# A change to a kernel

A Trainium2 kernel in raw Bass. Each change is traced through the code before it is run; then its result is given, and at the end why.

## The inputs

From the reference program:

~~~python
D_MODEL = 1024
BATCH = 1
SEQ = 1024
DEPTH = 1
DEC_BATCH = 8
DEC_SEQ = 1
PAST_LEN = 4096
PAGE_SIZE = 128
HEAD_DIM = 64
D_ATTN = D_MODEL // 2
N_HEADS = D_ATTN // HEAD_DIM
D_CONV = D_MODEL - D_ATTN
CONV_WIDTH = 3
WIN_KEYS = 128
DILATIONS = (1, 4, 16)
MAX_WINDOW = WIN_KEYS * max(DILATIONS)
N_GROUPS = 4
EXPERTS_PER_GROUP = 8
N_EXPERTS = N_GROUPS * EXPERTS_PER_GROUP
TOP_K = 2
D_EXPERT = D_MODEL // 2
MOE_BLOCK = 128
EPS = 1e-6
NEG = -1e30
kernel_name = 'hymba_dilated_shortconv_hmoe_step'
_drawn_inputs = setup_inputs
def setup_inputs(seed: int = 0) -> dict:
    key = jax.random.key(seed)
    ks = jax.random.split(key, 20)
    w_buf = min(MAX_WINDOW, PAST_LEN)
    def nrm(k, shape, scale):
        return jax.random.normal(k, shape, jnp.float32) * scale
    def gain(k, shape):
        return 1.0 + 0.01 * jax.random.normal(k, shape, jnp.float32)
    return {
        'x_prompt': nrm(ks[0], (BATCH, SEQ, D_MODEL), 1.0),
        'x_sample': nrm(ks[1], (DEC_BATCH, DEC_SEQ, D_MODEL), 1.0),
        'cache_k': nrm(ks[2], (DEPTH, DEC_BATCH, w_buf, N_HEADS, HEAD_DIM), 1.0),
        'cache_v': nrm(ks[3], (DEPTH, DEC_BATCH, w_buf, N_HEADS, HEAD_DIM), 1.0),
        'state_conv': nrm(ks[4], (DEPTH, DEC_BATCH, CONV_WIDTH - 1, D_CONV), 1.0),
        'norm_mix': gain(ks[5], (DEPTH, D_MODEL)),
        'w_in': nrm(ks[6], (DEPTH, D_MODEL, 3 * D_ATTN + 3 * D_CONV), D_MODEL ** -0.5),
        'conv_w': nrm(ks[7], (DEPTH, CONV_WIDTH, D_CONV), CONV_WIDTH ** -0.5),
        'norm_out_attn': gain(ks[8], (DEPTH, D_ATTN)),
        'norm_out_conv': gain(ks[9], (DEPTH, D_CONV)),
        'w_out': nrm(ks[10], (DEPTH, D_MODEL, D_MODEL), D_MODEL ** -0.5),
        'norm_ffn': gain(ks[11], (DEPTH, D_MODEL)),
        'w_router_group': nrm(ks[12], (DEPTH, D_MODEL, N_GROUPS), D_MODEL ** -0.5),
        'b_router_group': nrm(ks[13], (DEPTH, N_GROUPS), 0.01),
        'w_router_expert': nrm(ks[14], (DEPTH, D_MODEL, N_EXPERTS), D_MODEL ** -0.5),
        'b_router_expert': nrm(ks[15], (DEPTH, N_EXPERTS), 0.01),
        'w_gate': nrm(ks[16], (DEPTH, N_EXPERTS, D_MODEL, D_EXPERT), D_MODEL ** -0.5),
        'w_up': nrm(ks[17], (DEPTH, N_EXPERTS, D_MODEL, D_EXPERT), D_MODEL ** -0.5),
        'w_down': nrm(ks[18], (DEPTH, N_EXPERTS, D_EXPERT, D_MODEL), D_EXPERT ** -0.5),
        'norm_final': gain(ks[19], (D_MODEL,)),
    }
def setup_inputs(seed=0):
    import zlib
    import numpy as np
    out = dict(_drawn_inputs(seed))
    spreads = {}
    factors = {'norm_mix': 2.959,
     'norm_out_attn': 4.3,
     'norm_out_conv': 4.614,
     'norm_ffn': 3.223,
     'b_router_group': 8.0,
     'b_router_expert': 4.92,
     'norm_final': 5.648}
    for name, (base, spread) in spreads.items():
        noise = np.random.default_rng([zlib.crc32(name.encode()), seed]).standard_normal(out[name].shape)
        drawn = base * np.exp(spread * noise) if base else spread * noise
        out[name] = __import__('jax').numpy.asarray(drawn.astype(out[name].dtype))
    for name, factor in factors.items():
        out[name] = (out[name] * factor).astype(out[name].dtype)
    return out
~~~

## The kernel

This version passes the check below. Parts that the changes do not touch are left out, as marked.

~~~python
from contextlib import ExitStack
import numpy as np
import concourse.bass as bass
from concourse import mybir
F32 = mybir.dt.float32
F32R = mybir.dt.float32r
I32 = mybir.dt.int32
ALU = mybir.AluOpType
ACT = mybir.ActivationFunctionType
X = mybir.AxisListType.X
P = 128
D = 1024
KD = D // P
SEQ = 1024
NS = 8
NTOK = SEQ + NS
NT = SEQ // P + 1
NQ = SEQ // P
H = 8
DH = 64
DA = H * DH
MA = DA // P
# ... lines 23 to 38 left out
def rows(t):
    return P if t < NQ else NS
def constants():
# ... lines 42 to 51 left out
    smask = np.full((NS, NS, H), NEG, np.float32)
    smask[np.arange(NS), np.arange(NS)] = np.log(len(DIL))
    return const, amask, smask.reshape(NS, NS * H)
def program(nc, a):
    with ExitStack() as ctx:
# ... lines 57 to 80 left out
        srow = keep("srow", [3, DA])[0:NS]
        stat = keep("stat", [96])
        gates = keep("gates", [2, NT])
        gidx = keep("gidx", [NBLK], I32)[0:SLOTS]
        sidx = keep("sidx", [NBLK], I32)[0:SLOTS]
        oexp = keep("oexp", [OVER + 1], I32)
        gi_s = keep("gi_s", [1], I32)[0:SLOTS]
        si_s = keep("si_s", [1], I32)[0:SLOTS]
        ident, ramp = cst[:, 0:P], cst[:, P:2 * P]
        before, ones = cst[:, 2 * P:3 * P], cst[:, 3 * P:4 * P]
        tokv = cst[:, 4 * P:4 * P + NT]
        destv = cst[:, 4 * P + NT:4 * P + 2 * NT]
# ... lines 93 to 106 stand in the diff
        kT = pack("kT", [MA, NTOK])
        v = pack("v", [NQ, DA])
        pack = Pack(WEI, QT)
        h_hi = pack("h_hi", [KD, NTOK], F32R)
        h_lo = pack("h_lo", [KD, NTOK], F32R)
        w_raw = [pack(f"w_raw{s}", [KD, P]) for s in range(3)]
        w_hi = [pack(f"w_hi{s}", [KD, P], F32R) for s in range(2)]
        w_lo = [pack(f"w_lo{s}", [KD, P], F32R) for s in range(2)]
        own = pack("own", [DA])[0:NS]
        own_sum = pack("own_sum", [H])[0:NS]
        qT = at("qT", QT, [MA, NTOK])
        cT = at("cT", CT, [MA, NTOK])
        kn = at("kn", CT, [NQ, DA])
        pack = Pack(MISC, END)
# ... lines 121 to 123 left out
        z = pack("z", [NTOK])
        vT = [pack("vT0", [NTOK]), at("vT1", cc_at, [NTOK])]
        kv = pack("kv", [2, len(DIL) * DA])
        sscore = pack("sscore", [len(DIL) + 1, NS * H])
        sprob = pack("sprob", [3 * P + NS])[0:64]
        sprobT = pack("sprobT", [len(DIL) + 1, NS * H])
        ssm = pack("ssm", [NS * H])[0:NS]
        pack = Pack(WEI, WOUT)
# ... lines 132 to 138 stand in the diff
        xres = at("xres", XRES, [NT, D])
        pack = Pack(WEI + 16384, WOUT)
        a_hi = [pack(f"a_hi{s}", [2 * MA, P], F32R) for s in range(2)]
        a_lo = [pack(f"a_lo{s}", [2 * MA, P], F32R) for s in range(2)]
        pack = Pack(MISC, END)
        sq = [pack(f"sq{s}", [2 * MA, P]) for s in range(2)]
        sqs = [pack(f"sq_sum{s}", [2, P]) for s in range(2)]
        h2 = [pack(f"h2_{s}", [D]) for s in range(2)]
        h2T = [pack(f"h2T{s}", [KD, P]) for s in range(2)]
        gffn = pack("gffn", [D])
# ... lines 149 to 157 left out
        r_le, r_eq8, r_oh, r_le2 = (rt(f"rl{i}", [NT, EPG]) for i in range(4))
# ... lines 159 to 171 left out
        wd = [at(f"w_down{s}", WEI + WSLOT * s + 32768, [DE // P, D]) for s in range(2)]
        wd_lo = [at(f"w_down_lo{s}", WEI + WSLOT * s + 32768, [DE // P, D], F32R) for s in range(2)]
        wd_hi = at("w_down_hi", WEI + WSLOT * 2 + 32768, [DE // P, D], F32R)
        pack = Pack(TMP, END)
        xg = pack("x_rows", [D])[0:SLOTS]
# ... lines 177 to 181 left out
        ysb = pack("y_rows", [D])[0:SLOTS]
        NY, NO = 4, 3
        pack = Pack(WEI, QT)
        yt = [pack(f"y_tile{s}", [2, D]) for s in range(NY)]
        ot = [pack(f"out_tile{s}", [D]) for s in range(NO)]
        gfin = pack("gfin", [D])
        fjunk = pack("fjunk", [D])
        psum = ctx.enter_context(nc.psum_tensor("psum", [P, 8 * 512], F32))
        def bank(b, n=1):
            return psum[:, 512 * b:512 * (b + n)]
        h2_d = nc.dram_tensor("h2_rows", [NTOK, D], F32, kind="Internal").ap()
        y_d = nc.dram_tensor("y_rows", [2 * NTOK, D], F32, kind="Internal").ap()
# ... lines 194 to 210 left out
        group_done = sem("group_done")
# ... lines 212 to 235 left out
        an_ready = sem("an_ready")
        aT_ready = sem("aT_ready")
        aT_copied = sem("aT_copied")
# ... lines 239 to 301 left out
        column = {"q": 0, "k": DA, "v": 2 * DA, "b": 3 * DA, "c": 3 * DA + 512, "u": 3 * DA + 1024}
# ... lines 303 to 306 left out
        for kind, m in tiles[1:]:
# ... lines 308 to 310 left out
                    groups += [("vn", m - 1, j) for j in range(3)]
            if (kind, m) == ("k", 0):
                groups += [("rows", 0, 0)]
            if (kind, m) == ("v", 0):
                groups += [("rows", 1, 0)]
            if (kind, m) == ("v", MA - 1):
                groups += [("kn", i, 0) for i in range(NQ)] + [("vn", MA - 1, j) for j in range(3)]
        number = {g: i for i, g in enumerate(groups)}
# ... lines 319 to 325 stand in the diff
            e, n = taker[g]
            eng.wait_ge(act_emptied if e == "act" else dve_emptied, n)
        def group_psum(g):
            return bank(g % 4)
        SCORE_AT = 5
        TURN_AT = SCORE_AT + NS
        VALUES_AT = len(tiles) - 6
# ... lines 333 to 339 stand in the diff
        def _(sp):
            def load_win(t):
                kind, m = tiles[t]
                c = column[kind] + m * P
                if t >= 3:
                    sp.wait_ge(w_ready, t - 2)
                sp.dma_start(w_raw[t % 3], a["w_in"][:, c:c + P].rearrange("(k p) n -> p k n", p=P)
                             ).then_inc(win_in[t % 3], 16)
            def load_x(t):
                if t >= NXT:
                    sp.wait_ge(xn_ready, t - NXT + 1)
                src = a["x_prompt"][t * P:(t + 1) * P, :] if t < NQ else a["x_sample"]
                sp.dma_start(xt[t % NXT][0:rows(t), :], src).then_inc(x_in[t], 16)
# ... lines 353 to 365 left out
            for t in range(3, len(tiles)):
                load_win(t)
                if tiles[t] == ("b", 1):
                    for m in range(MA):
                        for j in range(3):
                            wait_emptied(sp, number["vn", m, j])
                    for i in range(2):
                        wait_emptied(sp, number["rows", i, 0])
                    for i in range(NQ):
                        wait_emptied(sp, number["kn", i, 0])
# ... lines 376 to 379 left out
            sp.wait_ge(group_done, len(groups))
# ... lines 381 to 394 left out
            sp.wait_ge(pv_done, NSTEP)
            for t in range(NT):
                src = a["x_prompt"][t * P:(t + 1) * P, :] if t < NQ else a["x_sample"]
                sp.dma_start(xres[0:rows(t), t, :], src).then_inc(xres_in[t], 16)
            sp.wait_ge(aT_ready, NQ)
# ... lines 400 to 417 left out
            sp.wait_ge(aT_copied, NQ)
# ... lines 419 to 423 left out
            def refill(e, s, sd):
                sp.wait_ge(first.gate_done, e - 2)
                sp.dma_start(wg[s], a["w_gate_flat"][bass.ds(e * D, D), :].rearrange("(k p) n -> p k n", p=P)
                             ).then_inc(first.gate_in[s], 16)
                sp.wait_ge(first.up_done, e - 2)
                sp.dma_start(wu[s], a["w_up_flat"][bass.ds(e * D, D), :].rearrange("(k p) n -> p k n", p=P)
# ... lines 430 to 439 left out
            with sp.If(more > 0):
                with sp.Fori(0, more, 1) as o:
                    e = sp.value_load(oexp[0:1, bass.ds(o, 1)], min_val=0, max_val=NE - 1)
                    sp.wait_ge(first.y_done, o + NE)
                    sp.dma_start(wg[0], a["w_gate_flat"][bass.ds(e * D, D), :].rearrange("(k p) n -> p k n", p=P)
                                 ).then_inc(further.gate_in[0], 16)
                    sp.dma_start(wu[0], a["w_up_flat"][bass.ds(e * D, D), :].rearrange("(k p) n -> p k n", p=P)
# ... lines 447 to 460 left out
            for t in range(NT):
# ... lines 462 to 464 left out
                dst = a["y_prompt"][P * t:P * (t + 1), :] if t < NQ else a["y_sample"]
# ... lines 466 to 471 left out
        def _(pe):
            mm = nc.tensor.matmul
            pe.wait_ge(const_in, 16)
            def proj(g):
                kind, i, n = groups[g]
                if g >= 4:
                    wait_emptied(pe, g - 4)
                ps = group_psum(g)
                if kind == "x":
                    w = rows(i)
# ... lines 482 to 488 stand in the diff
                        wait_emptied(pe, number["q" if i == 0 else "k", m, 2])
                    for m in range(MA):
                        ins = nc.tensor.transpose(ps[0:NS, m * P:(m + 1) * P],
                                                  (qT if i == 0 else kT)[:, m, SEQ:NTOK], ident)
                elif kind == "vn":
                    for c in range(3):
                        wait_emptied(pe, number["v", i, c])
                    for c in range(4 if n < 2 else 1):
                        t = 4 * n + c
                        w = rows(t)
                        ins = nc.tensor.transpose(ps[0:w, c * P:(c + 1) * P], vT[i % 2][:, t * P:t * P + w], ident)
                elif kind == "kn":
                    for m in range(MA):
                        ins = nc.tensor.transpose(ps[:, m * P:(m + 1) * P], kT[:, m, i * P:(i + 1) * P], ident)
                else:
# ... lines 504 to 506 left out
                    if t == 0:
                        for x in range(3 * n, 3 * n + 3):
                            for h in range(2):
                                wait_emptied(pe, number["x", x, h])
                    cols = slice(n * TC, (n + 1) * TC)
                    wh, wl = w_hi[t % 2], w_lo[t % 2]
                    for k in range(KD):
                        mm(ps[:, 0:TC], wh[:, k, :], h_hi[:, k, cols], start=(k == 0), stop=False)
                        mm(ps[:, 0:TC], wh[:, k, :], h_lo[:, k, cols], start=False, stop=False)
                        ins = mm(ps[:, 0:TC], wl[:, k, :], h_hi[:, k, cols], start=False, stop=(k == KD - 1))
                ins.then_inc(group_done, 1)
            def query_all_partitions(b):
                if b == 0:
                    wait_emptied(pe, number["rows", 0, 0])
                if b >= 2:
                    pe.wait_ge(scored, b - 1)
                mm(bank(4 + b % 2), ident[0:NS, b:b + 1].broadcast_to([NS, P]), srow[:, 0, :],
                   start=True, stop=True).then_inc(qb_ready, 1)
            def sample_scores_turned():
                pe.wait_ge(scored, NS + 1)
                ps = bank(6)[0:64, :]
                for r in range(3):
                    nc.tensor.transpose(ps[:, r * P:(r + 1) * P], sscore[:, r, :], ident)
                nc.tensor.transpose(ps[:, 3 * P:3 * P + NS], sscore[0:NS, 3, :], ident[0:NS, 0:NS]
                                    ).then_inc(sT_ready, 1)
            def sample_probs_turned():
                pe.wait_ge(sp_ready, 1)
                ps = bank(7)
                for r in range(3):
                    nc.tensor.transpose(ps[:, r * 64:(r + 1) * 64], sprob[:, r * P:(r + 1) * P], ident[0:64, 0:64])
                nc.tensor.transpose(ps[0:NS, 192:256], sprob[:, 3 * P:3 * P + NS], ident[0:64, 0:64]
                                    ).then_inc(spT_ready, 1)
            def sample_values(b):
# ... lines 540 to 547 left out
                for r in range(3):
                    for m in range(MA):
                        ins = mm(out[:, m, b * H:(b + 1) * H], kv[:, n % 2, r * DA + m * P:r * DA + (m + 1) * P],
                                 sprobT[:, r, b * H:(b + 1) * H], start=False, stop=(r == 2),
# ... lines 552 to 556 left out
            for g, (kind, i, n) in enumerate(groups):
                proj(g)
                if n < 2 or (kind, i) not in tiles:
                    continue
                t = tiles.index((kind, i))
                if SCORE_AT <= t < SCORE_AT + NS:
                    query_all_partitions(t - SCORE_AT)
                if t == TURN_AT:
                    sample_scores_turned()
                if t == TURN_AT + 4:
                    sample_probs_turned()
# ... lines 568 to 574 stand in the diff
                ps = bank(2 * (n % 2), 2)
                width = (i + 1) * P
                for at in range(0, width, 512):
                    w = min(512, width - at)
                    ins = mm(ps[:, at:at + w], qT[lo:lo + DH, m, i * P:(i + 1) * P], kT[lo:lo + DH, m, at:at + w],
                             start=True, stop=True)
                ins.then_inc(s_ready, 1)
            def pT_wait(n):
                if n % 3 == 0:
                    pe.wait_ge(pT_dve, n // 3 + 1)
# ... lines 585 to 591 stand in the diff
                ps = bank(4, 2)
                for j in range(i + 1):
# ... lines 594 to 627 stand in the diff
                    pe.wait_ge(wo_ready, KD)
                pe.wait_ge(sq_summed, t + 1)
                if t:
                    pe.wait_ge(std_ac_ready, t)
                for c in range(2):
                    ins = mm(bank(6)[0:w, 2 * t + c:2 * t + c + 1], sqs[t % 2][:, c, 0:w], ones[:, 0:1],
                             start=True, stop=True)
                ins.then_inc(ssq_ready, 1)
                pe.wait_ge(a_ready, t + 1)
                for half in range(2):
                    for c in range(2):
                        g = 4 * t + 2 * half + c
                        if g >= 4:
                            pe.wait_ge(o_used, g - 3)
                        out = bank(2 * half + c)[0:w, :]
                        cols = slice(half * 512, (half + 1) * 512)
                        for m in range(c * MA, (c + 1) * MA):
                            first_m, last_m = m == c * MA, m == (c + 1) * MA - 1
                            hi, lo = a_hi[t % 2][:, m, :], a_lo[t % 2][:, m, :]
                            if w < P:
                                out = bank(2 * half + c)
# ... lines 649 to 652 left out
            def route(t):
# ... lines 654 to 657 left out
                for half in range(2):
                    if t >= 1:
                        pe.wait_ge(h2T_copied, 2 * t)
                    for c in range(4):
                        k = 4 * half + c
                        ins = nc.tensor.transpose(bank(4 + half)[:, c * w:(c + 1) * w],
                                                  h2[t % 2][0:w, k * P:(k + 1) * P], ident[0:w, 0:w])
# ... lines 665 to 682 left out
            mm(bank(0)[:, NT * NE:(NT + 1) * NE], ones, r_sum[:, NQ, :], start=True, stop=False)
            mm(bank(0)[:, NT * NE:(NT + 1) * NE], ones[0:NS, :], r_hot[0:NS, NQ, :], start=False, stop=True
# ... lines 685 to 691 left out
            def turn_rows(f):
                for k in range(KD):
                    ins = nc.tensor.transpose(bank(4 + k // 4)[:, (k % 4) * SLOTS:(k % 4 + 1) * SLOTS],
                                              xg[:, k * P:(k + 1) * P], ident[0:SLOTS, 0:SLOTS])
# ... lines 696 to 703 left out
            def down(f, s, b):
                pe.wait_ge(f.down_split, b + 1)
                for half in range(2):
                    cols = slice(half * 512, (half + 1) * 512)
                    out = bank(2 + half)[0:SLOTS, :]
                    for m in range(DE // P):
                        if half == 0 and m % 2 == 0:
# ... lines 711 to 713 left out
                    if half == 0:
# ... lines 715 to 758 left out
        def unload_group(eng, copy, g):
            kind, i, n = groups[g]
            ps = group_psum(g)
            if kind == "k":
                return copy(kT[:, i, n * TC:(n + 1) * TC], ps[:, 0:TC])
            if kind == "rows":
                return copy(srow[:, i, :], ps[0:NS, :])
            if kind == "v":
                return copy(vT[i % 2][:, n * TC:(n + 1) * TC], ps[:, 0:TC])
            if kind == "vn":
                cols = slice(i * P, (i + 1) * P)
                if n == 2:
                    return copy(srow[:, 2, cols], ps[0:NS, 0:P])
                return copy(v[:, 4 * n:4 * n + 4, cols], ps[:, :].rearrange("p (t c) -> p t c", t=4))
            if kind == "kn":
                return copy(kn[:, i, :], ps[:, :])
        @block.scalar
        def _(act):
            steps = [0]
            def step(ins):
                steps[0] += 1
                ins.then_inc(act_step, 1)
                act.wait_ge(act_step, steps[0])
            def square_sum(t):
                w = rows(t)
                act.wait_ge(x_in[t], 16)
                step(nc.scalar.activation(junk[0:w, :], xt[t % NXT][0:w, :], ACT.Square, accum_out=ssq_x[0:w, t:t + 1]))
                nc.scalar.activation(std_x[0:w, t:t + 1], ssq_x[0:w, t:t + 1], ACT.Sqrt, bias=eps[0:w, :],
                                     scale=1.0 / D).then_inc(std_ready, 1)
            def upper_weights(t):
                act.wait_ge(win_in[t % 3], 16 * (t // 3 + 1))
                if t >= 2:
                    kind, m = tiles[t - 2]
# ... lines 792 to 799 stand in the diff
                    upper_weights(tiles.index((kind, i)) + 1)
                if kind == "x":
                    w = rows(i)
                    act.wait_ge(group_done, g + 1)
# ... lines 804 to 811 stand in the diff
                        ins = nc.scalar.mul(qT[:, i, n * TC:(n + 1) * TC], group_psum(g)[:, 0:TC], DH ** -0.5)
                    elif kind == "c":
                        if i >= 1:
                            wait_emptied(act, number["u", i - 1, n])
                        else:
                            act.wait_ge(group_done, number["vn", MA - 1, 2] + 1)
                        ins = nc.scalar.copy(cc[:, n * TC:(n + 1) * TC], group_psum(g)[:, 0:TC])
                    else:
                        if kind == "v" and i >= 2:
                            act.wait_ge(group_done, number["vn", i - 2, 2] + 1)
# ... lines 822 to 824 left out
                    continue
                if tiles.index((kind, i)) == TURN_AT + 2:
                    act.wait_ge(smax_ready, 1)
                    nc.scalar.activation(sprob, bank(6)[0:64, 0:3 * P + NS], ACT.Exp, bias=sneg,
                                         accum_out=sl).then_inc(sexp_ready, 1)
                if tiles.index((kind, i)) == TURN_AT + 4:
                    act.wait_ge(spT_ready, 1)
                    nc.scalar.copy(sprobT[0:NS, 3, :], bank(7)[0:NS, 192:256])
# ... lines 833 to 867 stand in the diff
                w = rows(t)
                if t == 0:
                    act.wait_ge(wo_ready, KD)
                    act.wait_ge(pT_ready, NSTEP)
                    act.wait_ge(pv_done, NSTEP)
                if t >= 2:
                    act.wait_ge(o_ready, 4 * (t - 1))
                    act.wait_ge(sq_summed, t - 1)
# ... lines 876 to 880 left out
            def roots(t):
# ... lines 882 to 885 left out
                nc.scalar.activation(std_ac[0:w, :], bank(6)[0:w, 2 * t:2 * t + 2], ACT.Sqrt, bias=eps[0:w, :],
                                     scale=1.0 / DA).then_inc(std_ac_ready, 1)
            def root_ffn(t):
# ... lines 889 to 895 left out
                nc.scalar.activation(std_f[0:w, c:c + 1], ssq_f[0:w, c:c + 1], ACT.Sqrt, bias=eps[0:w, :],
                                     scale=1.0 / D).then_inc(std_f_ready, 1)
            def copy_h2T(t):
                w = rows(t)
                for half in range(2):
                    act.wait_ge(h2T_ready, 2 * t + half + 1)
                    if t >= 2:
                        act.wait_ge(lg_ready, t - 1)
                    nc.scalar.copy(h2T[t % 2][:, 4 * half:4 * half + 4, 0:w],
                                   bank(4 + half)[:, 0:4 * w].rearrange("p (k t) -> p k t", k=4)
# ... lines 906 to 958 left out
            for t in range(NT):
# ... lines 960 to 965 left out
                nc.scalar.activation(std_f[0:w, c:c + 1], ssq_f[0:w, c:c + 1], ACT.Sqrt, bias=eps[0:w, :],
                                     scale=1.0 / D).then_inc(fin_std, 1)
        @block.vector
        def _(dve):
            vec = nc.vector
            steps = [0]
            def step(ins):
                steps[0] += 1
                ins.then_inc(dve_step, 1)
                dve.wait_ge(dve_step, steps[0])
            def normalise(t):
# ... lines 977 to 985 stand in the diff
                vec.tensor_tensor(w_lo[t % 2], w_raw[t % 3], w_hi[t % 2].bitcast(F32), ALU.subtract
                                  ).then_inc(w_ready, 1)
            def sample_scores(b):
                dve.wait_ge(kv_in[b % 2], 48 * (b // 2 + 1))
                dve.wait_ge(qb_ready, b + 1)
                q = bank(4 + b % 2)
                for r in range(3):
                    keys = kv[:, b % 2, r * DA:(r + 1) * DA]
                    step(vec.tensor_tensor(keys, keys, q, ALU.mult))
                    ins = vec.tensor_reduce(sscore[:, r, b * H:(b + 1) * H], keys.rearrange("p (h d) -> p h d", h=H),
                                            X, ALU.add)
                ins.then_inc(scored, 1)
            def own_scores():
                dve.wait_ge(small_in, 16 * 4)
                step(vec.tensor_tensor(own, srow[:, 1, :], srow[:, 0, :], ALU.mult))
                step(vec.tensor_reduce(own_sum, own.rearrange("p (h d) -> p h d", h=H), X, ALU.add))
                vec.tensor_tensor(sscore[0:NS, 3, :].rearrange("p (b h) -> p b h", b=NS),
                                  ssm.rearrange("p (b h) -> p b h", b=NS),
                                  own_sum.unsqueeze(1).broadcast_to([NS, NS, H]), ALU.add).then_inc(scored, 1)
            def conv(m):
                step(vec.tensor_scalar(z[:, 0:SEQ], u[:, 0:SEQ], cw[:, m, 0:1], None, ALU.mult))
                for j in (1, 2):
                    step(vec.scalar_tensor_tensor(out=z[:, 0:SEQ], in0=u[:, j:j + SEQ], scalar=cw[:, m, j:j + 1],
                                                  in1=z[:, 0:SEQ], op0=ALU.mult, op1=ALU.add))
                zs = z[:, SEQ:NTOK]
                step(vec.tensor_scalar(zs, cstate[:, m, 0, :], cw[:, m, 0:1], None, ALU.mult))
                for j in (1, 2):
                    src = cstate[:, m, 1, :] if j == 1 else u[:, SEQ + 2:NTOK + 2]
                    step(vec.scalar_tensor_tensor(out=zs, in0=src, scalar=cw[:, m, j:j + 1], in1=zs,
                                                  op0=ALU.mult, op1=ALU.add))
# ... lines 1016 to 1023 stand in the diff
                    lower_weights(tiles.index((kind, i)) + 1)
                if taker[g][0] == "dve":
                    dve.wait_ge(group_done, g + 1)
                    ps = group_psum(g)
                    if kind == "x":
                        w = rows(i)
                        dve.wait_ge(h_hi_ready, 2 * i + n + 1)
                        there = slice(i * P, i * P + w)
                        ins = vec.tensor_tensor(h_lo[:, 4 * n:4 * n + 4, there],
                                                ps[:, 0:4 * w].rearrange("p (k t) -> p k t", k=4),
                                                h_hi[:, 4 * n:4 * n + 4, there].bitcast(F32), ALU.subtract)
                    elif kind == "q":
                        ins = vec.tensor_scalar(qT[:, i, n * TC:(n + 1) * TC], ps[:, 0:TC], DH ** -0.5, None, ALU.mult)
                    elif kind == "u":
                        if i == 0 and n == 0:
                            step(vec.memset(u[:, 0:2], 0.0))
                        wait_emptied(dve, number["c", i, n])
                        ins = vec.tensor_tensor(u[:, 2 + n * TC:2 + (n + 1) * TC], ps[:, 0:TC],
                                                cc[:, n * TC:(n + 1) * TC], ALU.mult)
                    elif kind == "b":
                        if i == 0 and n == 0:
                            dve.wait_ge(kn_out, 16)
                        ins = vec.tensor_tensor(cT[:, i, n * TC:(n + 1) * TC], ps[:, 0:TC],
                                                z[:, n * TC:(n + 1) * TC], ALU.mult)
                    else:
                        if kind == "v" and i >= 2:
# ... lines 1050 to 1057 stand in the diff
                if kind == "u":
                    if i == 0:
                        dve.wait_ge(small_in, 16 * 4)
                    dve.wait_ge(dve_emptied, taker[g][1])
                    conv(i)
                if SCORE_AT <= t < SCORE_AT + NS:
                    sample_scores(t - SCORE_AT)
                if t == SCORE_AT + NS - 1:
                    own_scores()
                if t == TURN_AT + 1:
                    dve.wait_ge(sT_ready, 1)
                    step(vec.tensor_reduce(smx, bank(6)[0:64, 0:3 * P + NS], X, ALU.max))
                    vec.tensor_scalar(sneg, smx, -1.0, None, ALU.mult).then_inc(smax_ready, 1)
                if t == TURN_AT + 3:
                    dve.wait_ge(sexp_ready, 1)
                    step(vec.reciprocal(srl, sl))
                    vec.tensor_scalar(sprob, sprob, srl, None, ALU.mult).then_inc(sp_ready, 1)
            dve.wait_ge(spv_ready, 1)
            out = bank(4).rearrange("p (m b h) -> p m b h", m=8, b=NS)
            for m in range(MA):
                for e in range(2):
                    part = slice(e * DH, (e + 1) * DH)
                    ins = vec.tensor_copy(qT[part, m, SEQ:NTOK], out[part, m, :, 2 * m + e])
            ins.then_inc(s_attn, 1)
            def mask(n):
                i = n // H
                w = (i + 1) * P
                if n == 0:
                    dve.wait_ge(mask_in, 16)
                dve.wait_ge(s_ready, n + 1)
                if n >= 3:
                    dve.wait_ge(pT_ready, n - 2)
                c = n % 3
                step(vec.tensor_tensor_reduce(sm[c][:, 0:w], bank(2 * (n % 2), 2)[:, 0:w], amask[:, SEQ - w:SEQ],
# ... lines 1092 to 1119 stand in the diff
                    divide(n - 3)
                if 2 <= n < NSTEP + 2 and (n - 2) % 3 == 0:
                    copy_pT(n - 2)
                if n in split_step:
                    lower_wo(split_step[n])
            def lower_attention(t):
                w = rows(t)
                dve.wait_ge(sq_ready, t + 1)
# ... lines 1128 to 1138 left out
            def residual(t):
# ... lines 1140 to 1142 left out
                step(vec.reciprocal(rst_ac[0:w, :], std_ac[0:w, :]))
                for half in range(2):
                    x = xres[0:w, t, half * 512:(half + 1) * 512]
                    for c in range(2):
                        dve.wait_ge(o_ready, 4 * t + 2 * half + c + 1)
                        ins = vec.scalar_tensor_tensor(out=x, in0=bank(2 * half + c)[0:w, :], scalar=rst_ac[0:w, c:c + 1],
                                                       in1=x, op0=ALU.mult, op1=ALU.add)
                        ins.then_inc(o_used, 1)
                        dve.wait_ge(o_used, 4 * t + 2 * half + c + 1)
            def router_rows(t):
# ... lines 1153 to 1155 left out
                step(vec.reciprocal(rst_f[0:w, c:c + 1], std_f[0:w, c:c + 1]))
                vec.scalar_tensor_tensor(out=h2[c][0:w, :], in0=xres[0:w, t, :], scalar=rst_f[0:w, c:c + 1],
                                         in1=gffn[0:w, :], op0=ALU.mult, op1=ALU.mult).then_inc(h2_ready, 1)
# ... lines 1159 to 1173 left out
            vec.tensor_tensor(lg[0:NS, NQ, :], bank(7)[0:NS, NQ * NR:NT * NR], rbias[0:NS, :], ALU.add
# ... lines 1175 to 1182 left out
            def first_index(dst, eq, n):
                step(vec.scalar_tensor_tensor(out=eq, in0=eq, scalar=-float(n), in1=ramps(n), op0=ALU.mult,
# ... lines 1185 to 1193 left out
            for g in range(NGRP):
                el = lg[:, :, NGRP + g * EPG:NGRP + (g + 1) * EPG]
                dst = r_le if g == 0 else r_eq8
                step(vec.tensor_tensor(dst, el, r_goh[:, :, g:g + 1].broadcast_to([P, NT, EPG]), ALU.mult))
# ... lines 1198 to 1203 left out
            step(vec.scalar_tensor_tensor(out=r_le2, in0=r_oh, scalar=-3e38, in1=r_le, op0=ALU.mult, op1=ALU.add))
# ... lines 1205 to 1208 left out
            for c, idx in enumerate((r_i1, r_i2)):
                step(vec.scalar_tensor_tensor(out=r_e[:, c, :], in0=r_gi, scalar=float(EPG), in1=idx, op0=ALU.mult,
# ... lines 1211 to 1222 left out
            step(vec.reciprocal(r_pg, r_sg))
            dve.wait_ge(vexp_ready, 1)
            step(vec.tensor_scalar(r_den, r_vd, 1.0, None, ALU.add))
            step(vec.reciprocal(r_t9, r_den))
            step(vec.tensor_tensor(gates[:, 0, :], r_t9, r_pg, ALU.mult))
            step(vec.tensor_tensor(gates[:, 1, :], gates[:, 0, :], r_vd, ALU.mult))
            step(vec.tensor_scalar(r_mul, ramp[:, 1:MORE + 1], float(SLOTS), None, ALU.mult))
# ... lines 1230 to 1235 left out
            step(vec.tensor_tensor_scan(r_inc, ones[:, 0:NE], r_ob, 0.0, ALU.mult, ALU.add))
            step(vec.tensor_tensor(r_exc, r_inc, r_ob, ALU.subtract))
            for c, hot in enumerate((r_hot1, r_hot2)):
                step(vec.tensor_tensor(r_big, hot, r_rank[:, 0:NT, :], ALU.mult))
                step(vec.tensor_reduce(r_r[:, c, :], r_big, X, ALU.add))
                step(vec.tensor_tensor(r_big, hot, r_exc.unsqueeze(1).broadcast_to([P, NT, NE]), ALU.mult))
# ... lines 1242 to 1247 left out
            step(vec.scalar_tensor_tensor(out=r_j, in0=r_q, scalar=-float(SLOTS), in1=r_r, op0=ALU.mult, op1=ALU.add))
            step(vec.tensor_tensor(r_blk, r_so, r_q, ALU.add))
            step(vec.tensor_tensor(r_blk, r_blk, r_e, ALU.subtract))
            step(vec.scalar_tensor_tensor(out=r_blk, in0=r_blk, scalar=float(NE - 1), in1=r_is, op0=ALU.add,
                                          op1=ALU.mult))
            step(vec.tensor_tensor(r_blk, r_blk, r_e, ALU.add))
            for n in range(2 * NT):
                t, c = divmod(n, 2)
# ... lines 1256 to 1258 left out
                vec.tensor_scalar(hot_slot[c][0:w, :], ramp[0:w, 0:SLOTS], r_j[0:w, c, t:t + 1],
                                  (tokv, destv)[c][0:w, t:t + 1], ALU.is_equal, ALU.mult)
# ... lines 1261 to 1270 left out
            step(vec.tensor_scalar(row, tab, float(NTOK), -float(NTOK), ALU.is_gt, ALU.mult))
            step(vec.scalar_tensor_tensor(out=row, in0=tab, scalar=-1.0, in1=row, op0=ALU.add, op1=ALU.add))
            step(vec.tensor_scalar(row, row, 0.0, None, ALU.max))
            step(vec.tensor_scalar(r_tab2[0:SLOTS], tab, 0.0, DROP, ALU.is_equal, ALU.mult))
# ... lines 1275 to 1286 left out
            def hidden(f, n):
# ... lines 1288 to 1291 left out
                for m in pieces:
                    vec.tensor_tensor(hid[:, m, :], up[:, m, :], sg[:, m, :], ALU.mult).then_inc(f.pieces, 1)
# ... lines 1294 to 1339 left out
            def add_experts(t):
# ... lines 1341 to 1343 left out
                for c in range(2):
                    ins = vec.scalar_tensor_tensor(out=x, in0=yt[t % NY][0:w, c, :], scalar=gates[0:w, c, t:t + 1], in1=x,
                                                   op0=ALU.mult, op1=ALU.add)
# ... lines 1347 to 1349 left out
            def finish(t):
# ... lines 1351 to 1353 left out
                step(vec.reciprocal(rst_f[0:w, c:c + 1], std_f[0:w, c:c + 1]))
                if t >= NO:
                    dve.wait_ge(out_sent[t % NO], 16 * (t // NO))
                vec.scalar_tensor_tensor(out=ot[t % NO][0:w, :], in0=xres[0:w, t, :], scalar=rst_f[0:w, c:c + 1],
                                         in1=gfin[0:w, :], op0=ALU.mult, op1=ALU.mult).then_inc(fin_out, 1)
# ... lines 1359 to 1365 left out
        def _(pool):
            gp = nc.gpsimd
            def hold(f, cell):
                gp.tensor_tensor(stat[0:1, cell:cell + 1], ones[0:1, 0:1], ones[0:1, 0:1], ALU.mult
# ... lines 1370 to 1376 left out
            pool.wait_ge(x_in[NQ], 16)
            for n in range(2 * NS):
# ... lines 1379 to 1383 left out
                for r, d in enumerate(DIL):
                    keys = src[b, WBUF - d * WIN:WBUF, :].rearrange("(j d) c -> j d c", d=d)[:, 0, :]
                    gp.dma_start(kv[:, n % 2, r * DA:(r + 1) * DA], keys).then_inc(kv_in[n % 2], 16)
# ... lines 1387 to 1417 left out
            gp.memset(stat[0:1, 95:96], 0.0).then_inc(all_sent, 1)
_OUT = {
    "y_prompt": (SEQ, D), "y_sample": (NS, D), "k_prompt": (SEQ, DA), "v_prompt": (SEQ, DA),
    "conv_u": (P, MA, NS + 2), "k_sample": (NS, DA), "v_sample": (NS, DA), "conv_sample_old": (NS, DA),
}
def kernel(**inputs):
# ... lines 1424 to 1428 left out
    arrays = {
        "x_prompt": x["x_prompt"][0], "x_sample": x["x_sample"][:, 0], "w_in": x["w_in"][0],
        "cache_k": x["cache_k"][0].reshape(NS, WBUF, DA), "cache_v": x["cache_v"][0].reshape(NS, WBUF, DA),
# ... lines 1432 to 1455 left out
    u = got["conv_u"].transpose(2, 1, 0).reshape(NS + 2, DA)
    conv_sample = np.stack([got["conv_sample_old"], u[2:]], axis=1)
    return (got["y_prompt"][None], got["y_sample"][:, None], got["k_prompt"].reshape(1, 1, SEQ, H, DH),
            got["v_prompt"].reshape(1, 1, SEQ, H, DH), u[None, None, 0:2],
            got["k_sample"].reshape(1, NS, 1, H, DH), got["v_sample"].reshape(1, NS, 1, H, DH), conv_sample[None])
~~~

## The check

Each version is built for the chip and then run in the instruction-level simulator with its race detector on. The run must end, and the outputs must be finite and agree with the reference within bounds. A version can fail by a data race, a semaphore race, a deadlock, NaN or inf, wrong values, a read of memory that it has not written, or a refusal by the build. The simulator fills memory that was never written with NaN and refuses most reads of bytes that still belong to an earlier tile. The race detector takes semaphore waits and drains, with what follows from them, as order. Queue order serves between TensorE's matmuls and transposes, except in the row-tile case below; on another engine it does not order a compute instruction's write after an earlier compute instruction's read, whatever the distance. It also counts as data races, when nothing orders them, two engines on one PSUM bank and 32-partition quadrant, reads included; two matmuls from different row tiles of one tiling mode into one bank and quadrant; and two Pool instructions in which different Q7 cores both read or both write the same 16 partitions, the cores being counted from each operand's start partition. A wait on an engine's compute instruction covers its earlier compute instructions. Most reads of SBUF or PSUM bytes last written under another tensor's name are refused, padding included.

## Change 1, to the kernel above

~~~diff
--- before.py
+++ after.py
@@ -93,14 +93,14 @@
         eps = cst[:, 4 * P + 2 * NT:4 * P + 2 * NT + 1]
         ssq_x, std_x, rst_x = stat[:, 0:9], stat[:, 9:18], stat[:, 18:27]
         mx_n, neg_n = stat[:, 27:30], stat[:, 30:33]
-        lsum, rl = stat[:, 33:49], stat[:, 49:65]
+        lsum, rl = stat[:, 33:65], stat[:, 80:82]
         smx, sneg, sl, srl = stat[0:64, 65:66], stat[0:64, 66:67], stat[0:64, 67:68], stat[0:64, 68:69]
         std_ac, rst_ac = stat[:, 70:72], stat[:, 72:74]
         ssq_f, std_f, rst_f = stat[:, 74:76], stat[:, 76:78], stat[:, 78:80]
-        NXT = 5
+        NXT, NXN = 4, 3
         pack = Pack(XRES, WEI)
         xt = [pack(f"x_tile{s}", [D]) for s in range(NXT)]
-        xn = [pack(f"xn{s}", [D]) for s in range(2)]
+        xn = [pack(f"xn{s}", [D]) for s in range(NXN)]
         gmix = pack("gmix", [D])
         junk = pack("junk", [D])
         pack = Pack(XRES, WEI)
@@ -132,7 +132,7 @@
         sm = [pack(f"scores{s}", [D]) for s in range(3)]
         pt = [pack(f"probsT{s}", [D]) for s in range(2)]
         amask = pack("amask", [SEQ])
-        an = [pack(f"attn{s}", [DA]) for s in range(2)]
+        an = [pack(f"attn{s}", [DA]) for s in range(4)]
         wo_raw = [at(f"wo_raw{s}", MISC + 4096 * s, [D]) for s in range(4)]
         wo_hi = at("wo_hi", WOUT, [KD, D], F32R)
         wo_lo = at("wo_lo", WOUT + 32768, [KD, D], F32R)
@@ -319,7 +319,7 @@
         taker = []
         taken = {"act": 0, "dve": 0}
         for i, g in enumerate(groups):
-            e = "act" if g[0] == "c" or (g[0] not in "ubx" and i % 2 == 0) else "dve"
+            e = "dve" if g[0] in "ubx" or (g[0] == "q" and i % 2) else "act"
             taken[e] += 1
             taker.append((e, taken[e]))
         def wait_emptied(eng, g):
@@ -333,7 +333,16 @@
         def values_after(t):
             n = t - VALUES_AT
             return [] if n < 0 else [0, 1] if n == 0 else [NS - 2, NS - 1] if n == 5 else [n + 1]
-        NSTEP = NQ * H
+        steps_of = [(b, h) for p in range(NQ // 2) for h in range(H) for b in (p, NQ - 1 - p)]
+        NSTEP = len(steps_of)
+        PAIR = 2 * H
+        def sum_column(n):
+            i, h = steps_of[n]
+            return H * (2 * (n // PAIR % 2) + (i % 2)) + h
+        def turned(k):
+            i = (k // 2, NQ - 1 - k // 2)[k % 2]
+            return i, 2 * (k // 2 % 2) + i % 2
+        turn_step = {PAIR * (k // 2 + 1) + 4 + 2 * (k % 2) + 1: k for k in range(NQ)}
         split_step = {36 + 3 * k: k for k in range(KD)}
         block = ctx.enter_context(nc.Block())
         @block.sync
@@ -482,7 +491,7 @@
                     pe.wait_ge(xn_ready, i + 1)
                     for c in range(4):
                         k = 4 * n + c
-                        ins = nc.tensor.transpose(ps[:, c * w:(c + 1) * w], xn[i % 2][0:w, k * P:(k + 1) * P],
+                        ins = nc.tensor.transpose(ps[:, c * w:(c + 1) * w], xn[i % NXN][0:w, k * P:(k + 1) * P],
                                                   ident[0:w, 0:w])
                 elif kind == "rows":
                     for m in range(MA):
@@ -568,7 +577,7 @@
                 for b in values_after(t):
                     sample_values(b)
             def scores(n):
-                i, h = divmod(n, H)
+                i, h = steps_of[n]
                 m, lo = h // 2, DH * (h % 2)
                 if n >= 2:
                     pe.wait_ge(masked, n - 1)
@@ -585,7 +594,7 @@
                 else:
                     pe.wait_ge(pT_act, n - n // 3)
             def turn_probs(n):
-                i = n // H
+                i = steps_of[n][0]
                 pe.wait_ge(exped, n + 1)
                 if n >= 1:
                     pT_wait(n - 1)
@@ -594,34 +603,37 @@
                     ins = nc.tensor.transpose(ps[:, j * P:(j + 1) * P], sm[n % 3][:, j * P:(j + 1) * P], ident)
                 ins.then_inc(pT_ready, 1)
             def weigh_values(n):
-                i, h = divmod(n, H)
+                i, h = steps_of[n]
                 pT_wait(n)
                 if n >= 2:
                     pe.wait_ge(an_ready, n - 1)
-                if n >= H + 3 and (n - 3) % H == 0:
-                    pe.wait_ge(aT_copied, (n - 3) // H)
+                if n + 2 in turn_step:
+                    pe.wait_ge(aT_copied, turn_step[n + 2] + 1)
                 pair = slice(h // 2 * P, (h // 2 + 1) * P)
                 for j in range(i + 1):
                     ins = mm(bank(6 + n % 2)[:, 0:P], pt[n % 2][:, j * P:(j + 1) * P], v[:, j, pair],
                              start=(j == 0), stop=(j == i))
                 ins.then_inc(pv_done, 1)
-            def turn_attention(i):
-                pe.wait_ge(an_ready, min(H * (i + 1) + 2, NSTEP))
+            def turn_attention(n, k):
+                a_slot = turned(k)[1]
+                pe.wait_ge(an_ready, min(n - 3, NSTEP))
+                if k and n - 4 >= NSTEP:
+                    pe.wait_ge(aT_copied, k)
                 for m in range(MA):
-                    ins = nc.tensor.transpose(bank(7)[:, m * P:(m + 1) * P], an[i % 2][:, m * P:(m + 1) * P], ident)
+                    ins = nc.tensor.transpose(bank(7)[:, m * P:(m + 1) * P], an[a_slot][:, m * P:(m + 1) * P], ident)
                 ins.then_inc(aT_ready, 1)
             for g in range(len(groups) - 4, len(groups)):
                 wait_emptied(pe, g)
             pe.wait_ge(s_attn, 1)
-            for n in range(NSTEP + 6):
+            for n in range(NSTEP + 8):
                 if n < NSTEP:
                     scores(n)
                 if 3 <= n < NSTEP + 3:
                     weigh_values(n - 3)
                 if 2 <= n < NSTEP + 2:
                     turn_probs(n - 2)
-                if n >= H + 5 and (n - 5) % H == 0:
-                    turn_attention((n - 5) // H - 1)
+                if n in turn_step:
+                    turn_attention(n, turn_step[n])
             def project(t):
                 w = rows(t)
                 if t == 0:
@@ -792,8 +804,8 @@
                     act.wait_ge(group_done, number[kind, m, 2] + 1)
                 nc.scalar.copy(w_hi[t % 2], w_raw[t % 3]).then_inc(w_hi_ready, 1)
             act.wait_ge(const_in, 16)
-            square_sum(0)
-            square_sum(1)
+            for t in range(NXN):
+                square_sum(t)
             upper_weights(0)
             for g, (kind, i, n) in enumerate(groups):
                 if n == 0 and (kind, i) in tiles and tiles.index((kind, i)) + 1 < len(tiles):
@@ -804,8 +816,8 @@
                     nc.scalar.copy(h_hi[:, 4 * n:4 * n + 4, i * P:i * P + w],
                                    group_psum(g)[:, 0:4 * w].rearrange("p (k t) -> p k t", k=4)
                                    ).then_inc(h_hi_ready, 1)
-                    if n == 0 and i + 2 < NT:
-                        square_sum(i + 2)
+                    if n == 0 and i + NXN < NT:
+                        square_sum(i + NXN)
                 if taker[g][0] == "act":
                     act.wait_ge(group_done, g + 1)
                     if kind == "q":
@@ -833,35 +845,36 @@
                     nc.scalar.copy(sprobT[:, 0:3, :], bank(7)[:, 0:192].rearrange("p (r c) -> p r c", r=3)
                                    ).then_inc(spT_copied, 1)
             def copy_pT(n):
-                w = (n // H + 1) * P
+                w = (steps_of[n][0] + 1) * P
                 act.wait_ge(pT_ready, n + 1)
                 if n >= 2:
                     act.wait_ge(pv_done, n - 1)
                 nc.scalar.copy(pt[n % 2][:, 0:w], bank(4, 2)[:, 0:w]).then_inc(pT_act, 1)
             def exponent(n):
-                i, h = divmod(n, H)
+                i, h = steps_of[n]
                 w = (i + 1) * P
                 act.wait_ge(masked, n + 1)
-                if h == 0 and i >= 2:
-                    act.wait_ge(an_ready, H * (i - 1))
-                c = (i % 2) * H + h
+                if n >= 2 * PAIR:
+                    act.wait_ge(an_ready, n - 2 * PAIR + 1)
+                c = sum_column(n)
                 nc.scalar.activation(sm[n % 3][:, 0:w], sm[n % 3][:, 0:w], ACT.Exp, bias=neg_n[:, n % 3:n % 3 + 1],
                                      accum_out=lsum[:, c:c + 1]).then_inc(exped, 1)
-            def copy_aT(i):
-                act.wait_ge(aT_ready, i + 1)
+            def copy_aT(k):
+                i = turned(k)[0]
+                act.wait_ge(aT_ready, k + 1)
                 nc.scalar.copy(qT[:, :, i * P:(i + 1) * P], bank(7).rearrange("p (m t) -> p m t", m=MA)
                                ).then_inc(aT_copied, 1)
             def upper_wo(k):
                 act.wait_ge(wo_in[k % 4], 16 * (k // 4 + 1))
                 nc.scalar.activation(wo_hi[:, k, :], wo_raw[k % 4], ACT.Copy, scale=gout[:, k:k + 1]
                                      ).then_inc(wo_hi_ready, 1)
-            for n in range(NSTEP + 6):
+            for n in range(NSTEP + 8):
                 if 2 <= n < NSTEP + 2 and (n - 2) % 3:
                     copy_pT(n - 2)
                 if n < NSTEP:
                     exponent(n)
-                if n >= H + 5 and (n - 5) % H == 0:
-                    copy_aT((n - 5) // H - 1)
+                if n in turn_step:
+                    copy_aT(turn_step[n])
                 if n in split_step:
                     upper_wo(split_step[n])
             def squares(t):
@@ -977,9 +990,9 @@
                 w = rows(t)
                 dve.wait_ge(std_ready, t + 1)
                 step(vec.reciprocal(rst_x[0:w, t:t + 1], std_x[0:w, t:t + 1]))
-                if t >= 2:
-                    dve.wait_ge(group_done, number["x", t - 2, 1] + 1)
-                vec.scalar_tensor_tensor(out=xn[t % 2][0:w, :], in0=xt[t % NXT][0:w, :], scalar=rst_x[0:w, t:t + 1],
+                if t >= NXN:
+                    dve.wait_ge(group_done, number["x", t - NXN, 1] + 1)
+                vec.scalar_tensor_tensor(out=xn[t % NXN][0:w, :], in0=xt[t % NXT][0:w, :], scalar=rst_x[0:w, t:t + 1],
                                          in1=gmix[0:w, :], op0=ALU.mult, op1=ALU.mult).then_inc(xn_ready, 1)
             def lower_weights(t):
                 dve.wait_ge(w_hi_ready, t + 1)
@@ -1016,8 +1029,8 @@
                 vec.tensor_copy(uout[:, m, :], u[:, SEQ:NTOK + 2]).then_inc(u_ready, 1)
             dve.wait_ge(const_in, 16)
             dve.wait_ge(gmix_in, 16)
-            normalise(0)
-            normalise(1)
+            for t in range(NXN):
+                normalise(t)
             lower_weights(0)
             for g, (kind, i, n) in enumerate(groups):
                 if n == 0 and (kind, i) in tiles and tiles.index((kind, i)) + 1 < len(tiles):
@@ -1050,8 +1063,8 @@
                             dve.wait_ge(group_done, number["vn", i - 2, 2] + 1)
                         ins = unload_group(dve, vec.tensor_copy, g)
                     ins.then_inc(dve_emptied, 1)
-                    if kind == "x" and n == 1 and i + 2 < NT:
-                        normalise(i + 2)
+                    if kind == "x" and n == 1 and i + NXN < NT:
+                        normalise(i + NXN)
                 if n < 2 or (kind, i) not in tiles:
                     continue
                 t = tiles.index((kind, i))
@@ -1092,28 +1105,29 @@
                                               1.0, NEG, ALU.add, ALU.max, mx_n[:, c:c + 1]))
                 vec.tensor_scalar(neg_n[:, c:c + 1], mx_n[:, c:c + 1], -1.0, None, ALU.mult).then_inc(masked, 1)
             def copy_pT(n):
-                w = (n // H + 1) * P
+                w = (steps_of[n][0] + 1) * P
                 dve.wait_ge(pT_ready, n + 1)
                 if n >= 2:
                     dve.wait_ge(pv_done, n - 1)
                 vec.tensor_copy(pt[n % 2][:, 0:w], bank(4, 2)[:, 0:w]).then_inc(pT_dve, 1)
             def divide(n):
-                i, h = divmod(n, H)
-                c = (i % 2) * H + h
+                i, h = steps_of[n]
+                c = sum_column(n)
+                r = rl[:, n % 2:n % 2 + 1]
                 dve.wait_ge(exped, n + 1)
-                step(vec.reciprocal(rl[:, c:c + 1], lsum[:, c:c + 1]))
+                step(vec.reciprocal(r, lsum[:, c:c + 1]))
                 dve.wait_ge(pv_done, n + 1)
-                if h == 0 and i >= 2:
-                    dve.wait_ge(aT_ready, i - 1)
+                if n >= 2 * PAIR and n % PAIR == 0:
+                    dve.wait_ge(aT_ready, 2 * (n // PAIR - 1))
                 half = h % 2 * DH
-                vec.tensor_scalar(an[i % 2][:, h * DH:(h + 1) * DH], bank(6 + n % 2)[:, half:half + DH],
-                                  rl[:, c:c + 1], None, ALU.mult).then_inc(an_ready, 1)
+                vec.tensor_scalar(an[c // H][:, h * DH:(h + 1) * DH], bank(6 + n % 2)[:, half:half + DH],
+                                  r, None, ALU.mult).then_inc(an_ready, 1)
             def lower_wo(k):
                 dve.wait_ge(wo_hi_ready, k + 1)
                 vec.scalar_tensor_tensor(out=wo_lo[:, k, :], in0=wo_raw[k % 4], scalar=gout[:, k:k + 1],
                                          in1=wo_hi[:, k, :].bitcast(F32), op0=ALU.mult, op1=ALU.subtract
                                          ).then_inc(wo_ready, 1)
-            for n in range(NSTEP + 6):
+            for n in range(NSTEP + 8):
                 if n < NSTEP:
                     mask(n)
                 if 3 <= n < NSTEP + 3:
~~~

### Trace

1. Hunks in order.
- Stat columns: `lsum` becomes 33:65 (32 columns) and `rl` becomes 80:82. `NXT, NXN = 4, 3`, so `xt` has 4 slots and `xn` has 3.
- `an` gets 4 slots in the WEI pack.
- `taker`: every group except u, b, x and odd-index q goes to ACT.
- New helpers `steps_of`, `PAIR`, `sum_column`, `turned` and `turn_step`.
- PE: `xn[i % NXN]`; `scores`, `turn_probs` and `weigh_values` take their block from `steps_of`, and `turn_attention` its slot from `turned`; the loop is NSTEP + 8.
- ACT: `square_sum` prefetch of 3; `copy_pT`, `exponent` and `copy_aT` renumbered.
- DVE: `normalise` with 3 slots; `copy_pT` and `divide` renumbered; the loop is NSTEP + 8.

2. Stat columns. `lsum` ends at 65, where `smx` begins. `rl` at 80:82 follows `rst_f` at 78:80 and lies inside the 96 columns. The Pool `hold` cells are chosen in lines left out. No overlap is visible.

3. X-phase space. Old: 5 + 2 + gmix + junk = 9 × 4096 = 36864 bytes. New: 4 + 3 + 2 = 9 × 4096, the same. gmix stays at offset 28672.

4. X-phase order. Is an `xt` slot refilled too early? `load_x(4)` waits `xn_ready >= 1`, so normalise(0) has finished, and that waited `std_ready`, hence square_sum(0). Both readers of xt[0] are covered. For `xn`, normalise(3) waits `number["x", 0, 1] + 1`, the last transpose that reads xn[0]. In the middle, normalise(5) waits for x group 2 and writes xn[2]; at the end normalise(8) waits for x group 5 and writes xn[2] again. PE reads `xn[i % NXN]`, which matches. Whether SP issues gmix before `load_x(4)` is in lines left out.

5. The taker. "k", "rows", "v", "vn" and "kn" all go to ACT. Does some DVE reader lose an order? `own_scores` reads srow rows 0 and 1. It follows `qb_ready` 8, which PE raises after the proj calls of tile 12, and each proj waits `wait_emptied(pe, g - 4)`. ACT's copies to srow are thus behind a semaphore. The vT write still has its wait for vn i-2. Sound.

6. Space for `an`. sm 12288 + pt 8192 + amask 4096 + an 8192 = 32768 bytes from WEI. The later `Pack(WEI + 16384, WOUT)` holds a_hi and a_lo, 4 × 4096 = 16384, which also ends at WEI + 32768. So WOUT is at least there and an fits. an[2] and an[3] now share bytes with a_lo[1]. DVE writes those after `sq_ready`, which ACT raises after copy_aT(7), which waited `aT_ready` 8. Ordered.

7. Step tables. `steps_of` runs (0,0), (7,0), (0,1), (7,1), and so on; n = 16 starts pair (1,6), and n = 63 is (4,7). `sum_column`: pair 0 uses slots 0 and 1, pair 1 slots 3 and 2, pair 2 slots 0 and 1. `turned(k)` gives the same slots. `turn_step` keys are 21, 23, 37, 39, 53, 55, 69 and 71, and the last trip is 71, so all eight run.

8. Bank 7. At n = 21 PE waits `an_ready >= 18`, so divide(17) has read bank 7. weigh_values(19) at n = 22 finds 21 in turn_step and waits `aT_copied` 1. At n = 23 the wait is 20, then weigh_values(21) waits for 2. At 69, min(66, 64) = 64 and `aT_copied` 6; at 71, `aT_copied` 7. Bank 7 is guarded throughout, and no cycle shows: divide(17) runs at DVE trip 20 and needs only PE trip 20.

9. Reuse of lsum, rl and an. exponent(32) waits `an_ready` 1, so divide(0), the last reader of that column, is done. divide(32) waits `aT_ready` 2, the two turns of pair 0; divide(48) waits for 4. rl[n % 2] is rewritten by divide(n); the reciprocal step in divide(n-1) waits on a later DVE instruction than the read in divide(n-2). Covered.

10. Do all users of the step number take their block from `steps_of`? scores, weigh_values, turn_probs, both copy_pT, exponent and divide do. The printed `def mask(n)` has `i = n // H` and `w = (i + 1) * P`, and no hunk contains those lines: the DVE hunks cover 1050–1057 and resume inside the same function at 1092, after them. So mask keeps the old order.

11. Follow n = 0. The new block is 0 and mask's i is 0; w = 128 on both sides. Correct.

12. Follow n = 1. `steps_of[1]` is (7, 0). PE writes `bank(2, 2)` with width 1024. mask(1) has i = 0 and w = 128, so it writes only `sm[1][:, 0:128]`, with the diagonal mask `amask[:, 896:1024]`, and raises `masked` to 2. ACT exponent(1) has i = 7 and w = 1024, and runs `activation(sm[1][:, 0:1024], sm[1][:, 0:1024], ACT.Exp, ...)`.

13. Who wrote `sm[1][:, 128:1024]` under that name? Nothing earlier: mask(1) is the first writer of sm[1], and exponent(1) is its first reader. Those bytes sit at WEI + 4096 onwards, and `h_hi` (8 × 1032 × 4 = 33024 bytes from WEI) lay there and was filled in the projection. The read takes bytes last written under the name h_hi, which the check refuses.

14. Could something fail sooner? The projection phase showed nothing in steps 3 to 5, and exponent(0) reads only the 128 columns written. Had the read been allowed, the values would be wrong as well: blocks would be masked at wrong widths, e.g. n = 15 is (7, 7) with mask width 256. For late small blocks, mask(62) would read 1024 columns where scores(62), block 3, wrote 512. These come later than n = 1.

15. Weighing. The unchanged `i = n // H` in mask meets the reordered steps at the second attention step on every schedule. The first consequence expected is exponent(1) reading sm[1] columns 128 to 1023, which hold h_hi's bytes. Wrong values and NaN rank behind, because the refusal comes at the read. The forecast is a failure by a stale read.

Verdict before the run: it reads memory that it has not written, or goes out of bounds (chance of passing: 3 in 100).

### Result

The version read memory that it had not written, or went out of bounds.

~~~text
RuntimeError: Attempt to read data for sbuf tensor scores1_98 (id: 55) accessed memory that's potentially conflicting with
  - h_hi_73 (line 63, 
~~~

## Trying a fix

Steps 10 to 13 found this: the message's `scores1` is `sm[1]` and its `h_hi` the earlier tenant of those bytes, read by exponent(1) over 1024 columns after mask(1), still on `i = n // H`, had written 128. The mask's block has to come from `steps_of`, as everywhere else.

~~~diff
--- before.py
+++ after.py
@@ -1094,5 +1094,5 @@
             ins.then_inc(s_attn, 1)
             def mask(n):
-                i = n // H
+                i = steps_of[n][0]
                 w = (i + 1) * P
                 if n == 0:
~~~

With the block from `steps_of`, mask(n) writes the same (i + 1) * P columns that scores(n) fills and exponent(n) reads, so n = 1 covers all 1024 columns. The bank pair and `sm` slot go by n and stay as they are. No space or semaphore count changes. The risk is a second fault the first one hid: a DMA or slot wait in left-out lines tied to the old attention order, or the wider `lsum` and four `an` slots. Chance of passing: 77 in 100.

The patched version passed the check.

The run confirms that `i = steps_of[n][0]` in `mask` cures the fault: the refused read is gone, the outputs agree within the bounds, and no second fault appeared. The order of steps, the slots and the waits of the change are kept, and no order is added. The forecast's risk in left-out lines was a guess and did not show. The pass is the simulator's and settles nothing about the chip.

## Why change 1 failed

The deciding rule is the check's: most reads of SBUF or PSUM bytes last written under another tensor's name are refused, and this one was. In `exponent(1)` those bytes begin at column 128 of `sm[1]`, which is WEI + 4608. Before the change every user of the step number took `n // H`, so the written and read widths agreed.

A chip would be harmed too (not run): by the code, the probabilities of columns 128 to 1023 would be formed from stale `h_hi` data, and later blocks would be masked at wrong widths.

The trace in hindsight. The forecast was right, and steps 10 to 13 decided it. The printed part of the message names the two tensors that step 13 names, but not the instruction that read them; that it was `exponent(1)` follows from the code. Step 13 is loose in its offset: WEI + 4096 is where `sm[1]` begins, and its column 128 is at WEI + 4608, still inside the 33024 bytes of `h_hi`. Steps 2, 4 and 6 rested partly on left-out lines: the `hold` cells, the gmix load and the value of WOUT. The patched version keeps those places and passed, which settles them for the simulator only. The wrong masking of step 14 is removed by the same repaired line.

To carry over. When a change replaces the arithmetic that maps a step number to its block, search every user of the step number, including lines no hunk shows, and compare written and read widths at the first step where the old and new mappings differ.
